# A change to a kernel

A Trainium2 kernel in Tile. Each change is traced through the code before it is run; then its result is given, and at the end why.

## The inputs

From the reference program:

~~~python
D_MODEL = 1024
BATCH = 1
SEQ = 256
DEPTH = 2
MIX_WIDTH = D_MODEL
POOL_WIDTH = D_MODEL // 2
POOL_WINDOWS = (2, 4, 8, 16)
POOL_GROUPS = len(POOL_WINDOWS)
POOL_GC = POOL_WIDTH // POOL_GROUPS
HEAD_DIM = 64
NSA_HEADS = (MIX_WIDTH - POOL_WIDTH) // HEAD_DIM
KV_GROUPS = 2
HEADS_PER_GROUP = NSA_HEADS // KV_GROUPS
N_BRANCH = 3
CMP_LEN = 32
CMP_STRIDE = 16
SEL_LEN = 64
SEL_TOPN = 16
WINDOW = 512
Q_BLOCK = 128
D_FF = 4 * D_MODEL
ROPE_THETA = 10000.0
EPS = 1e-6
NEG = -1e30
FORCED_SCORE = 1e4
Q_COLS = NSA_HEADS * HEAD_DIM
KV_COLS = KV_GROUPS * HEAD_DIM
GATE_COLS = NSA_HEADS * N_BRANCH
IN_COLS = POOL_WIDTH + Q_COLS + 2 * N_BRANCH * KV_COLS + GATE_COLS
kernel_name = "hybrid_pool_nsa_adaln_trunk"
_drawn_inputs = setup_inputs
def setup_inputs(seed: int = 0) -> dict:
    key = jax.random.key(seed)
    ks = jax.random.split(key, 20)
    f32 = jnp.float32
    L, D = DEPTH, D_MODEL
    nrm = lambda k, shape, s: jax.random.normal(k, shape, f32) * s
    return {
        "x": nrm(ks[0], (BATCH, SEQ, D), 1.0),
        "c": nrm(ks[1], (BATCH, D), 1.0),
        "w_mod": nrm(ks[2], (L, D, 6 * D), 0.5 * D ** -0.5),
        "b_mod": nrm(ks[3], (L, 6 * D), 0.01),
        "norm1": 1.0 + nrm(ks[4], (L, D), 0.05),
        "norm2": 1.0 + nrm(ks[5], (L, D), 0.05),
        "w_in": nrm(ks[6], (L, D, IN_COLS), D ** -0.5),
        "pool_w": nrm(ks[7], (L, POOL_GROUPS, POOL_GC, POOL_GC), POOL_GC ** -0.5),
        "pool_scale": 0.5 + nrm(ks[8], (L, POOL_WIDTH), 0.1),
        "q_norm": 1.0 + nrm(ks[9], (L, HEAD_DIM), 0.05),
        "k_norm": 1.0 + nrm(ks[10], (L, N_BRANCH, HEAD_DIM), 0.05),
        "cmp_pe": nrm(ks[11], (L, 2, CMP_LEN, HEAD_DIM), 0.5),
        "cmp_w1": nrm(ks[12], (L, 2, CMP_LEN * HEAD_DIM, HEAD_DIM), (CMP_LEN * HEAD_DIM) ** -0.5),
        "cmp_w2": nrm(ks[13], (L, 2, HEAD_DIM, HEAD_DIM), HEAD_DIM ** -0.5),
        "w_out": nrm(ks[14], (L, MIX_WIDTH, D), MIX_WIDTH ** -0.5),
        "w_ff1": nrm(ks[15], (L, D, D_FF), D ** -0.5),
        "w_ff2": nrm(ks[16], (L, D_FF, D), D_FF ** -0.5),
    }
def setup_inputs(seed=0):
    import zlib
    import numpy as np
    out = dict(_drawn_inputs(seed))
    spreads = {}
    factors = {'norm1': 6.2, 'q_norm': 8.0, 'k_norm': 8.0}
    for name, (base, spread) in spreads.items():
        noise = np.random.default_rng([zlib.crc32(name.encode()), seed]).standard_normal(out[name].shape)
        drawn = base * np.exp(spread * noise) if base else spread * noise
        out[name] = __import__('jax').numpy.asarray(drawn.astype(out[name].dtype))
    for name, factor in factors.items():
        out[name] = (out[name] * factor).astype(out[name].dtype)
    return out
~~~

## The kernel

This version passes the check below. Lines that stand in the diff are not repeated here, as marked.

~~~python
import math
from contextlib import ExitStack
import numpy as np
import concourse.bass as bass
import concourse.tile as tile
from concourse import mybir
from concourse._compat import with_exitstack
F32 = mybir.dt.float32
F32R = mybir.dt.float32r
BF16 = mybir.dt.bfloat16
AF = mybir.ActivationFunctionType
ALU = mybir.AluOpType
AX = mybir.AxisListType
L, D, S, P = 2, 1024, 256, 128
NT = S // P
KD = D // P
DFF = 4096
KF = DFF // P
# ... lines 19 to 29 stand in the diff
    return ap.bitcast(F32)
@with_exitstack
def trunk(ctx: ExitStack, tc: tile.TileContext, ins, out):
    nc = tc.nc
    V, A, G, T, SP = nc.vector, nc.scalar, nc.gpsimd, nc.tensor, nc.sync
    const = ctx.enter_context(tc.tile_pool(name="const", bufs=1))
    state = ctx.enter_context(tc.tile_pool(name="state", bufs=1))
    wraw = ctx.enter_context(tc.tile_pool(name="wraw", bufs=6))
    wsp = ctx.enter_context(tc.tile_pool(name="wsp", bufs=5))
    small = ctx.enter_context(tc.tile_pool(name="small", bufs=2))
    ps = ctx.enter_context(tc.tile_pool(name="ps", bufs=2, space=bass.MemoryType.PSUM))
    def bank(tag, bufs, name):
        return ps.tile([P, 512], F32, tag=tag, bufs=bufs, name=name)
    def acc_bank(name):
        return bank("acc", 2, name)
    def s_bank(name):
        return bank("s", 4, name)
    def t_bank(name):
        return bank("t", 2, name)
    ident = const.tile([P, P], F32, name="ident")
    SP.dma_start(ident, ins["ident"])
    ccol = const.tile([P, KD], F32, name="ccol")
    SP.dma_start(ccol, ins["c"])
    vec = const.tile([P, L, NV], F32, name="vec")
    SP.dma_start(vec, ins["vec"])
    xT = state.tile([P, KD, S], F32, name="xT")
    SP.dma_start(xT, ins["x"])
    ones = const.tile([P, 2], F32, name="ones")
    V.memset(ones, 1.0)
    mhalf = const.tile([P, 12], F32, name="mhalf")
    V.memset(mhalf, -0.5)
    ce = const.tile([P, KD], F32, name="ce")
    A.activation(ce, ccol, AF.Exp, scale=-1.0)
    V.tensor_scalar(ce, ce, 1.0, None, op0=ALU.add)
    V.reciprocal(ce, ce)
    V.tensor_mul(ce, ce, ccol)
    cb = const.tile([P, D], F32, name="cb")
    for h in range(2):
        pc = t_bank("pc")
        for k in range(4):
            T.matmul(pc[:, k * P:(k + 1) * P], ce[:, 4 * h + k:4 * h + k + 1].to_broadcast([P, P]), ident,
                     start=True, stop=True)
        A.copy(cb[:, h * 512:(h + 1) * 512], pc)
    mod = const.tile([P, L, 48], F32, name="mod")
    def mod_block(l, b):
        w = wraw.tile([P, NA], F32, tag="raw", name="wm")
        SP.dma_start(w[:, :D], ins["w_mod"][l, b])
        V.scalar_tensor_tensor(w[:, :D], w[:, :D], 1.0, cb, op0=ALU.mult, op1=ALU.mult,
                               accum_out=mod[:, l, b:b + 1])
# ... lines 79 to 86 stand in the diff
        hi = wsp.tile([P, NA], F32R, tag="hi", name="hi")
        lo = wsp.tile([P, NA], F32R, tag="lo", name="lo")
        A.copy(hi[:, :n], w[:, :n])
        V.tensor_tensor(lo[:, :n], w[:, :n], raw(hi[:, :n]), op=ALU.subtract)
        return hi[:, :n], lo[:, :n]
    def mm3(o, lhs, rhs, start, stop, **kw):
        T.matmul(o, lhs[0], rhs[0], start=start, stop=False, **kw)
        T.matmul(o, lhs[0], rhs[1], start=False, stop=False, **kw)
        T.matmul(o, lhs[1], rhs[0], start=False, stop=stop, **kw)
    def sumsq_chunk(acc, k):
        sq = small.tile([P, S], F32, tag="sq", name="sq")
        A.activation(sq, xT[:, k], AF.Square)
        if k == 0:
            G.tensor_copy(acc, sq)
        elif k < KD - 1:
            G.tensor_add(acc, acc, sq)
        return sq
    def rnorm(acc, sq):
        pss = t_bank("pss")
        for t in range(NT):
            ts = slice(t * P, (t + 1) * P)
            T.matmul(pss[:, 2 * t:2 * t + 2], acc[:, ts], ones, start=True, stop=False)
            T.matmul(pss[:, 2 * t:2 * t + 2], sq[:, ts], ones, start=False, stop=True)
        v = small.tile([P, 2], F32, tag="v", name="v")
        V.tensor_scalar(v, pss[:, 0:4:2], 1.0 / D, EPS, op0=ALU.mult, op1=ALU.add)
        r = small.tile([P, 2], F32, tag="r", name="r")
        G.tensor_tensor(r, v, mhalf[:, :2], op=ALU.pow)
        pr = t_bank("pr")
        for t in range(NT):
            T.matmul(pr[:, t * P:(t + 1) * P], r[:, t:t + 1].to_broadcast([P, P]), ident, start=True, stop=True)
# ... lines 117 to 134 stand in the diff
        sq = sumsq_chunk(acc0, k)
    rb = rnorm(acc0, sq)
    late = {}
    def late_consts():
# ... lines 139 to 145 stand in the diff
        late["identb"] = const.tile([P, P], BF16, name="identb")
# ... lines 147 to 176 stand in the diff
            ca = rp.tile([P, NT, 3, HD], F32, name="ca")
            sb = rp.tile([P, NT, 3, HD], F32, name="sb")
            for t in range(NT):
                for tab, src, go in ((ca, cosT, 0), (sb, sinT, 3)):
                    G.tensor_mul(tab[:, t], src[:, t], gain[:, l, go:go + 3])
            def by_type(a):
                return ((a[:, :8].unsqueeze(1), 0, 1, 8), (a[:, 8:].rearrange("p (y h) d -> p y h d", y=2), 1, 2, 2))
            def mul_tab(o, a, tab, c):
# ... lines 185 to 211 stand in the diff
                            sb[:, t], slice(32 * h, 32 * h + 32))
# ... lines 213 to 239 stand in the diff
            SP.dma_start(w2, ins["cmp_w2"][l])
# ... lines 241 to 250 stand in the diff
            for m in range(16):
                T.matmul(ph[:, :62], w1[:, m], tb[:, m], start=(m == 0), stop=(m == 15))
            cx = ap.tile([P, 30], F32, name="cx")
            for kv in range(2):
                hs = slice(kv * HD, (kv + 1) * HD)
                V.tensor_copy(cx[hs], ph[hs, 30 * kv:30 * kv + 30])
                V.tensor_scalar(cx[hs], cx[hs], ph[hs, 60 + kv:61 + kv], None, op0=ALU.add)
            cy = ap.tile([P, 30], F32, name="cy")
            A.activation(cy, cx, AF.Exp, scale=-1.0)
            V.tensor_scalar(cy, cy, 1.0, None, op0=ALU.add)
            V.reciprocal(cy, cy)
            V.tensor_mul(cy, cy, cx)
            pkv = t_bank("pkv")
            T.matmul(pkv[:30, :P], cy, w2, start=True, stop=True)
            kv_s = ap.tile([30, 2, HD], F32, name="kvs")
            V.tensor_copy(kv_s, pkv[:30, :P].rearrange("p (a d) -> p a d", a=2))
            kq = ap.tile([30, HD], F32, name="kq")
            kss = ap.tile([30, 1], F32, name="kss")
            A.activation(kq, kv_s[:, 0], AF.Square, accum_out=kss)
            V.tensor_scalar(kss, kss, 1.0 / HD, EPS, op0=ALU.mult, op1=ALU.add)
            krs = ap.tile([30, 1], F32, name="krs")
            G.tensor_tensor(krs, kss, mhalf[:30, :1], op=ALU.pow)
            ck = ap.tile([30, 2, HD], F32, name="ck")
            V.tensor_mul(ck, late["cmpc"], late["cmpg"][:, l])
            kn = ap.tile([30, HD], F32, name="kn")
            V.tensor_scalar(kn, kv_s[:, 0], krs, None, op0=ALU.mult)
            kr = ap.tile([30, HD], F32, name="kr")
            for h in range(2):
                V.tensor_mul(kr[:, 32 * h:32 * h + 32], kn[:, 32 - 32 * h:64 - 32 * h], ck[:, 1, 32 * h:32 * h + 32])
            V.tensor_mul(kn, kn, ck[:, 0])
            V.tensor_add(kn, kn, kr)
            kbd = ap.tile([30, 2, HD], F32, name="kbd")
            for g in range(2):
                V.tensor_scalar(kbd[:, g], kn, late["half"][:, g:g + 1], None, op0=ALU.mult)
            pkc = t_bank("pkc")
            T.transpose(pkc[:, :30], kbd.rearrange("p g d -> p (g d)"), ident[:30, :30])
            kcT = ap.tile([P, 30], F32, name="kcT")
            V.tensor_copy(kcT, pkc[:, :30])
            pv = t_bank("pv")
            T.matmul(pv[:120, :HD], late["rep"], kv_s[:, 1], start=True, stop=True)
            vrep = ap.tile([120, HD], F32, name="vrep")
            V.tensor_copy(vrep, pv[:120, :HD])
            bv = ap.tile([120, 8, HD], F32, name="bv")
            V.tensor_mul(bv, vrep.unsqueeze(1).to_broadcast([120, 8, HD]),
                         late["bmask"].unsqueeze(2).to_broadcast([120, 8, HD]))
            oc = []
            for t in range(NT):
                pc = t_bank("psc")
                for j in range(4):
                    T.matmul(pc[:, 30 * j:30 * j + 30], qT[:, j, t * P:(t + 1) * P], kcT, start=True, stop=True)
                sc = ab.tile([P, 8, NCMP], F32, tag="sc", name="sc")
                V.tensor_add(sc, pc[:, :120].rearrange("p (h n) -> p h n", n=NCMP),
                             late["cmask"][:, t, 0].unsqueeze(1).to_broadcast([P, 8, NCMP]))
                mx = ab.tile([P, 8], F32, tag="mx", name="mx")
                V.tensor_reduce(mx, sc, axis=AX.X, op=ALU.max)
                V.tensor_sub(sc, sc, mx.unsqueeze(2).to_broadcast([P, 8, NCMP]))
                A.activation(sc, sc, AF.Exp)
                sm = ab.tile([P, 8], F32, tag="sm", name="sm")
                V.tensor_reduce(sm, sc, axis=AX.X, op=ALU.add)
                V.reciprocal(sm, sm)
                V.tensor_mul(sm, sm, gate[:, t, 0:8])
                V.tensor_mul(sc, sc, sm.unsqueeze(2).to_broadcast([P, 8, NCMP]))
                V.tensor_mul(sc, sc, late["cmask"][:, t, 1].unsqueeze(1).to_broadcast([P, 8, NCMP]))
                pt = t_bank("pct")
                T.transpose(pt[:120, :P], sc.rearrange("p h n -> p (h n)"), ident)
                pT = ab.tile([120, P], F32, tag="pcT", name="pcT")
                V.tensor_copy(pT, pt[:120, :P])
                po = t_bank("poc")
                T.matmul(po, pT, bv.rearrange("p h d -> p (h d)"), start=True, stop=True)
                o = ap.tile([P, 512], F32, name=f"oc{t}")
                A.copy(o, po)
                oc.append(o)
            def attend(t):
                po = [s_bank(f"po{b}") for b in range(2)]
                nk = t + 1
                sums = ap.tile([P, 2, 8], F32, name=f"sums{t}")
                for j in range(4):
                    for g in range(2):
                        hd = 2 * j + g
                        gs = slice(g * HD, (g + 1) * HD)
                        sc = s_bank("sc")
                        n = nk * P
                        s3 = sc[:, :2 * n].rearrange("p (b k) -> p b k", b=2)
                        for kb in range(nk):
                            ks = slice(kb * P, (kb + 1) * P)
                            T.matmul(s3[:, :, ks], qT[gs, j, t * P:(t + 1) * P], kT[gs, :, ks],
                                     start=True, stop=kb < t)
                        T.matmul(s3[:, :, t * P:], late["identb"],
                                 late["diagb"].unsqueeze(1).to_broadcast([P, 2, P]), start=False, stop=True)
                        nm = ab.tile([P, 2], F32, tag="nm", bufs=3, name="nm")
                        V.tensor_reduce(nm, s3, axis=AX.X, op=ALU.max, negate=True)
                        p = ab.tile([P, 2, S], F32, tag="p", bufs=3, name="p")
                        for b in range(2):
                            A.activation(p[:, b, :n], s3[:, b], AF.Exp, bias=nm[:, b:b + 1],
                                         accum_out=sums[:, b, hd:hd + 1])
                        pt = t_bank("pt")
                        for b in range(2):
                            for kb in range(nk):
                                i = b * nk + kb
                                T.transpose(pt[:, i * P:(i + 1) * P], p[:, b, kb * P:(kb + 1) * P], ident)
                        pT = ab.tile([P, 4, P], F32, tag="pT", bufs=3, name="pT")
# ... lines 352 to 360 stand in the diff
                for b in range(2):
                    tmp = ab.tile([P, 8, HD], F32, tag="ot", name="ot")
                    V.tensor_mul(tmp, po[b].rearrange("p (h d) -> p h d", d=HD),
                                 co[:, b].unsqueeze(2).to_broadcast([P, 8, HD]))
                    V.tensor_add(oc[t], oc[t], tmp.rearrange("p h d -> p (h d)"))
                pt = t_bank("pot")
                for j in range(4):
# ... lines 368 to 404 stand in the diff
                    for n2 in range(2):
                        n = 2 * nb + n2
# ... lines 407 to 444 stand in the diff
                    hi, lo = load_split(ins["w_ff2"][l, n, b], D)
                    for k in range(8):
                        ws = slice(k * P, (k + 1) * P)
# ... lines 448 to 466 stand in the diff
    inv = f(10000.0) ** (-np.arange(half, dtype=f) * f(2.0) / f(HD))
    def rot(pos):
        ang = pos.astype(f)[:, None] * inv[None, :]
        c, s = np.cos(ang), np.sin(ang)
        return np.concatenate([c, c], 1).astype(f), np.concatenate([-s, s], 1).astype(f)
    c, s = rot(np.arange(S))
    scale = f(1.0 / math.sqrt(HD))
    by_tok = lambda a: np.ascontiguousarray(a.reshape(NT, P, *a.shape[1:]).swapaxes(0, 1))
    cos = by_tok(np.stack([c * scale, c, c], 1))
    sin = by_tok(np.stack([s * scale, s, s], 1))
    end = np.arange(NCMP) * 16 + 31
    cc, cs = rot(end)
    cmpc = np.tile(np.stack([cc, cs], 1), (2, 1, 1))
    vis = end[None, :] <= np.arange(S)[:, None]
    cmask = by_tok(np.stack([np.where(vis, 0, NEG), vis], 1).astype(f))
    diag = np.where(np.arange(P)[None, :] <= np.arange(P)[:, None], 0, NEG).astype(f)
    hf = np.zeros((30, 2), f)
    hf[:15, 0] = 1
    hf[15:, 1] = 1
# ... lines 486 to 492 stand in the diff
    i = {k: np.asarray(v) for k, v in i.items()}
    o = {}
    o["x"] = i["x"][0].T.reshape(KD, P, S).swapaxes(0, 1)
    o["c"] = i["c"][0].reshape(KD, P).T
    order = [1, 0, 2, 4, 3, 5]
    wm = i["w_mod"].reshape(L, D, 6, KD, P)[:, :, order]
    o["w_mod"] = wm.transpose(0, 2, 3, 4, 1).reshape(L, 48, P, D)
    bm = i["b_mod"].reshape(L, 6, KD, P)[:, order].reshape(L, 48, P)
    o["vec"] = np.concatenate([bm, i["norm1"].reshape(L, KD, P), i["norm2"].reshape(L, KD, P),
                               i["pool_scale"].reshape(L, 4, P)], 1).transpose(2, 0, 1)
    w = i["w_in"]
    u, q, kv, gt = w[..., :512], w[..., 512:1024], w[..., 1024:1792], w[..., 1792:]
    q = q.reshape(L, D, 2, 4, HD).swapaxes(2, 3).reshape(L, D, 512)
    kv = kv.reshape(L, D, 2, 3, P)
    gt = gt.reshape(L, D, 2, 4, 3).transpose(0, 1, 4, 3, 2).reshape(L, D, 24)
    o["w_a"] = np.concatenate([q, kv[:, :, 0, 1], kv[:, :, 0, 2], kv[:, :, 1, 1], kv[:, :, 1, 2], gt],
                              -1).reshape(L, KD, P, NA)
    wb = np.concatenate([u, kv[:, :, 0, 0], kv[:, :, 1, 0]], -1)
    o["w_b"] = wb.reshape(L, KD, P, 6, P).transpose(0, 3, 2, 1, 4).reshape(L, 6, P, D)
    o["pool_w"] = i["pool_w"].transpose(0, 2, 1, 3)
    sw = lambda a: np.concatenate([a[..., 32:], a[..., :32]], -1)
    g = np.concatenate([i["q_norm"][:, None], i["k_norm"][:, 1:]], 1)
    g = np.concatenate([g, sw(g)], 1)
    o["gain"] = np.broadcast_to(g[None], (P, L, 6, HD))
    kc = i["k_norm"][:, 0]
    o["cmpg"] = np.broadcast_to(np.stack([kc, sw(kc)], 1)[None], (30, L, 2, HD))
    w1 = i["cmp_w1"].reshape(L, 2, 16, P, HD)
    o["cmp_w1"] = w1.transpose(0, 3, 2, 1, 4).reshape(L, P, 16, P)
    w2 = np.zeros((L, 2, HD, 2, HD), i["cmp_w2"].dtype)
    for a in range(2):
        w2[:, a, :, a] = i["cmp_w2"][:, a]
    o["cmp_w2"] = w2.reshape(L, P, P)
    o["cmp_pe"] = i["cmp_pe"].reshape(L, 2, 16, P).transpose(0, 3, 2, 1)
    wo = i["w_out"]
    nsa = wo[:, 512:].reshape(L, 2, 4, HD, D).swapaxes(1, 2).reshape(L, 512, D)
    wo = np.concatenate([wo[:, :512], nsa], 1).reshape(L, 2, 4, P, 4, 2, P)
    o["w_out"] = wo.transpose(0, 1, 4, 3, 2, 5, 6).reshape(L, 2, 4, P, D)
    o["w_ff1"] = i["w_ff1"].reshape(L, KD, P, KF, P).transpose(0, 3, 2, 1, 4).reshape(L, KF, P, D)
    o["w_ff2"] = i["w_ff2"].reshape(L, 4, 8, P, KD, P).transpose(0, 4, 1, 3, 2, 5).reshape(L, KD, 4, P, D)
    return o
def kernel(**inputs):
    import concourse.bacc as _bacc
    from concourse.bass_utils import run_bass_kernel_spmd as _run
    nc = _bacc.Bacc("TRN2", target_bir_lowering=False, num_devices=1)
    arrays, args = {}, {}
    for name, a in {**_layout(inputs), **_tables()}.items():
        a = np.ascontiguousarray(a)
        arrays[f"in_{name}"] = a
        args[name] = nc.dram_tensor(f"in_{name}", a.shape, mybir.dt.from_np(a.dtype), kind="ExternalInput").ap()
    out = nc.dram_tensor("out_0", (P, KD, S), F32, kind="ExternalOutput").ap()
    with tile.TileContext(nc) as tc:
        trunk(tc, args, out)
    r = _run(nc, [arrays], core_ids=[0])
    got = r.results[0]["out_0"]
    return np.ascontiguousarray(np.asarray(got).transpose(2, 1, 0).reshape(1, S, D))
~~~

## The check

Each version is built for the chip and then run in the instruction-level simulator with its race detector on. The run must end, and the outputs must be finite and agree with the reference within bounds. A version can fail by a data race, a semaphore race, a deadlock, NaN or inf, wrong values, a read of memory that it has not written, or a refusal by the build. The simulator fills memory that was never written with NaN and refuses most reads of bytes that still belong to an earlier tile. Tile gives a tile its slot at its first write; tiles of one tag take their slots in the order in which the code first writes them, while other ready work may be reordered; a deadlock over slots is found when the kernel is built. The race detector takes semaphore waits and drains, with what follows from them, as order. Queue order serves between TensorE's matmuls and transposes, except in the row-tile case below; on another engine it does not order a compute instruction's write after an earlier compute instruction's read, whatever the distance. It also counts as data races, when nothing orders them, two engines on one PSUM bank and 32-partition quadrant, reads included; two matmuls from different row tiles of one tiling mode into one bank and quadrant; and two Pool instructions in which different Q7 cores both read or both write the same 16 partitions, the cores being counted from each operand's start partition. A wait on an engine's compute instruction covers its earlier compute instructions. Most reads of SBUF or PSUM bytes last written under another tensor's name are refused, padding included.

## Change 1, to the kernel above

~~~diff
--- before.py
+++ after.py
@@ -19,11 +19,12 @@
 HD = 64
 NCMP = 15
 NA = 1048
-AG = (350, 350, 348)
+AG = (512, 256, 280)
 EPS = 1e-6
 NEG = -1e30
 WINDOWS = (2, 4, 8, 16)
 PAD = 16
+EARLY_FF = 4
 NV = 48 + 8 + 8 + 4
 O_SC1, O_SH1, O_G1, O_SC2, O_SH2, O_G2 = 0, 8, 16, 24, 32, 40
 def raw(ap):
@@ -79,8 +80,9 @@
     def mod_bias(l, o, n):
         V.tensor_add(mod[:, l, o:o + n], mod[:, l, o:o + n], vec[:, l, o:o + n])
     def mod_scale(l, o, n, norm_o):
-        V.scalar_tensor_tensor(mod[:, l, o:o + n], mod[:, l, o:o + n], 1.0, vec[:, l, norm_o:norm_o + n],
-                               op0=ALU.add, op1=ALU.mult)
+        m = mod[:, l, o:o + n]
+        V.scalar_tensor_tensor(m, m, 1.0, vec[:, l, o:o + n], op0=ALU.add, op1=ALU.add)
+        V.tensor_mul(m, m, vec[:, l, norm_o:norm_o + n])
     def load_split(src, n):
         w = wraw.tile([P, NA], F32, tag="raw", name="w")
         SP.dma_start(w[:, :n], src)
@@ -117,18 +119,26 @@
         rb = small.tile([P, S], F32, tag="rb", name="rb")
         A.copy(rb, pr[:, :S])
         return rb
-    def modulate(l, rb, k, o_sc, o_sh):
-        t = small.tile([P, S], F32, tag="mt", name="mt")
-        V.tensor_mul(t, xT[:, k], rb)
-        f = small.tile([P, S], F32, tag="mf", name="mf")
-        V.tensor_scalar(f, t, mod[:, l, o_sc + k:o_sc + k + 1], mod[:, l, o_sh + k:o_sh + k + 1],
-                        op0=ALU.mult, op1=ALU.add)
-        A.copy(hT[0][:, k], f)
-        V.tensor_tensor(hT[1][:, k], f, raw(hT[0][:, k]), op=ALU.subtract)
-    hT = [state.tile([P, KD, S], F32R, name=f"h{i}") for i in range(2)]
-    yT = [state.tile([P, KD, S], F32R, name=f"y{i}") for i in range(2)]
-    def hpair(k, sl=slice(0, S)):
-        return hT[0][:, k, sl], hT[1][:, k, sl]
+    H0, H1 = ([state.tile([P, KD, S + 2], F32R, name=f"h{b}{i}") for i in range(2)] for b in range(2))
+    def pair(h, k, sl=slice(0, S)):
+        return h[0][:, k, sl], h[1][:, k, sl]
+    def modulate(h, l, rb, k, o_sc, o_sh, eng=V):
+        t = small.tile([P, S], F32, tag="mt", bufs=3, name="mt")
+        eng.scalar_tensor_tensor(t, xT[:, k], mod[:, l, o_sc + k:o_sc + k + 1], rb, op0=ALU.mult, op1=ALU.mult)
+        sh = mod[:, l, o_sh + k:o_sh + k + 1]
+        hi, lo = pair(h, k)
+        A.activation(hi, t, AF.Identity, bias=sh)
+        V.scalar_tensor_tensor(lo, t, sh, raw(hi), op0=ALU.add, op1=ALU.subtract)
+    def scaled(h, l, k, o_sc):
+        sc = mod[:, l, o_sc + k:o_sc + k + 1]
+        hi, lo = pair(h, k)
+        A.activation(hi, xT[:, k], AF.Copy, scale=sc)
+        V.scalar_tensor_tensor(lo, xT[:, k], sc, raw(hi), op0=ALU.mult, op1=ALU.subtract)
+    def shift_cols(h, l, o_sh):
+        sh = mod[:, l, o_sh:o_sh + KD].unsqueeze(2).to_broadcast([P, KD, 2])
+        hi, lo = h[0][:, :, S:], h[1][:, :, S:]
+        V.tensor_copy(hi, sh)
+        V.tensor_tensor(lo, sh, raw(hi), op=ALU.subtract)
     acc0 = state.tile([P, S], F32, name="accq")
     sq = None
     for k in range(KD):
@@ -139,7 +149,7 @@
         for n, shape in (("cos", [P, NT, 3, HD]), ("sin", [P, NT, 3, HD]), ("gain", [P, L, 6, HD]),
                          ("cmpc", [30, 2, HD]), ("cmpg", [30, L, 2, HD]), ("cmask", [P, NT, 2, NCMP]),
                          ("diag", [P, P]), ("half", [30, 2]), ("rep", [30, 120]), ("bmask", [120, 8]),
-                         ("icount", [P, 4, S])):
+                         ("icount", [P, 4, PAD])):
             t = const.tile(shape, F32, name=n)
             SP.dma_start(t, ins[n])
             late[n] = t
@@ -147,30 +157,57 @@
         V.tensor_copy(late["identb"], ident)
         late["diagb"] = const.tile([P, P], BF16, name="diagb")
         V.tensor_copy(late["diagb"], late["diag"])
+    def project(h, l, n, cols):
+        hi, lo = load_split(ins["w_b"][l, n], D)
+        acc = acc_bank("pb")
+        for k in range(KD):
+            ws = slice(k * P, (k + 1) * P)
+            mm3(acc[:, :cols], (hi[:, ws], lo[:, ws]), pair(h, k, slice(0, cols)), k == 0, k == KD - 1)
+        return acc
+    def norm_late(src, rb, o):
+        t = small.tile([P, S], F32, tag="mt", bufs=3, name="nl")
+        V.tensor_mul(t, src[:, :S], rb)
+        A.activation(o, t, AF.Identity, bias=src[:, S:S + 1])
     for l in range(L):
+        first = l == 0
+        att = ExitStack()
+        ap = att.enter_context(tc.tile_pool(name=f"att{l}", bufs=1))
+        u = ap.tile([P, 4, PAD + S], F32, name="u")
+        G.memset(u[:, :, :PAD], 0.0)
+        kvT = ap.tile([P, 2, S], F32, name="kvT")
+        early = []
+        if not first:
+            rb = rnorm(acc0, sq)
+            for n, o in ((4, kvT[:, 0]), (5, kvT[:, 1]), (3, u[:, 3, PAD:])):
+                acc = project(H0, l, n, S + 2)
+                r0 = ap.tile([P, S + 2], F32, name=f"early{n}")
+                A.copy(r0, acc[:, :S + 2])
+                early.append((r0, o))
+            for k in range(KD):
+                modulate(H1, l, rb, k, O_SC1, O_SH1)
+            for r0, o in early:
+                norm_late(r0, rb, o)
         pa = {}
         for t in range(NT):
             for g in range(3):
                 pa[t, g] = s_bank("pa") if 3 * t + g < 4 else acc_bank("pa")
         for k in range(KD):
-            if l == 0:
+            if first:
                 mod_block(l, O_SC1 + k)
+                mod_scale(l, O_SC1 + k, 1, 48 + k)
                 mod_block(l, O_SH1 + k)
-                mod_bias(l, O_SC1 + k, 1)
                 mod_bias(l, O_SH1 + k, 1)
-                mod_scale(l, O_SC1 + k, 1, 48 + k)
-            modulate(l, rb, k, O_SC1, O_SH1)
+                modulate(H1, l, rb, k, O_SC1, O_SH1, eng=G)
             hi, lo = load_split(ins["w_a"][l, k], NA)
             for t in range(NT):
                 c0 = 0
                 for g, n in enumerate(AG):
-                    mm3(pa[t, g][:, :n], hpair(k, slice(t * P, (t + 1) * P)),
+                    mm3(pa[t, g][:, :n], pair(H1, k, slice(t * P, (t + 1) * P)),
                         (hi[:, c0:c0 + n], lo[:, c0:c0 + n]), k == 0, k == KD - 1)
                     c0 += n
-        if l == 0:
+        if first:
             late_consts()
-        with ExitStack() as att:
-            ap = att.enter_context(tc.tile_pool(name=f"att{l}", bufs=1))
+        with att:
             cosT, sinT, gain = late["cos"], late["sin"], late["gain"]
             rope = ExitStack()
             rp = rope.enter_context(tc.tile_pool(name=f"rope{l}", bufs=1))
@@ -185,27 +222,24 @@
                 for (oo, t0, ny, nh), (aa, *_) in zip(by_type(o), by_type(a)):
                     tt = tab[:, t0:t0 + ny, c].unsqueeze(2)
                     V.tensor_mul(oo, aa, tt.to_broadcast([P, ny, nh, tt.shape[-1]]))
-            qkv, qT, kT = [], None, None
             qT = ap.tile([P, 4, S], F32, name="qT")
             kT = ap.tile([P, 2, S], F32, name="kT")
             gate = ap.tile([P, NT, 24], F32, name="gate")
+            vs = []
+            heads = lambda a: a.rearrange("p (h d) -> p h d", d=HD)
             for t in range(NT):
-                x = ap.tile([P, NA], F32, name=f"qkv{t}")
-                qkv.append(x)
-                c0 = 0
-                for g, n in enumerate(AG):
-                    A.copy(x[:, c0:c0 + n], pa[t, g][:, :n])
-                    c0 += n
-                sq = rp.tile([P, 768], F32, tag="w0", bufs=2, name="sqk")
-                A.activation(sq, x[:, :768], AF.Square)
+                pq, pk, pv = (pa[t, g] for g in range(3))
+                sq = rp.tile([P, 12, HD], F32, tag="w0", bufs=2, name="sqk")
+                A.activation(sq[:, :8], heads(pq), AF.Square)
+                A.activation(sq[:, 8:], heads(pk[:, :256]), AF.Square)
                 ss = rp.tile([P, 12], F32, tag="ss", bufs=2, name="ss")
-                V.tensor_reduce(ss, sq.rearrange("p (h d) -> p h d", d=HD), axis=AX.X, op=ALU.add)
+                V.tensor_reduce(ss, sq, axis=AX.X, op=ALU.add)
                 V.tensor_scalar(ss, ss, 1.0 / HD, EPS, op0=ALU.mult, op1=ALU.add)
                 rs = rp.tile([P, 12], F32, tag="rs", bufs=2, name="rs")
                 G.tensor_tensor(rs, ss, mhalf, op=ALU.pow)
                 n1 = rp.tile([P, 12, HD], F32, tag="w1", bufs=2, name="n1")
-                V.tensor_mul(n1, x[:, :768].rearrange("p (h d) -> p h d", d=HD),
-                             rs.unsqueeze(2).to_broadcast([P, 12, HD]))
+                V.tensor_mul(n1[:, :8], heads(pq), rs[:, :8].unsqueeze(2).to_broadcast([P, 8, HD]))
+                V.tensor_mul(n1[:, 8:], heads(pk[:, :256]), rs[:, 8:].unsqueeze(2).to_broadcast([P, 4, HD]))
                 n2 = rp.tile([P, 12, HD], F32, tag="w0", bufs=2, name="n2")
                 for h in range(2):
                     mul_tab(n2[:, :, 32 * h:32 * h + 32], n1[:, :, 32 - 32 * h:64 - 32 * h],
@@ -213,27 +247,23 @@
                 mul_tab(n1, n1, ca[:, t], slice(0, HD))
                 V.tensor_add(n1, n1, n2)
                 nf = n1.rearrange("p h d -> p (h d)")
-                pq = t_bank("pq")
+                tq = t_bank("tq")
                 for j in range(4):
-                    T.transpose(pq[:, j * P:(j + 1) * P], nf[:, j * P:(j + 1) * P], ident)
-                V.tensor_copy(qT[:, :, t * P:(t + 1) * P], pq.rearrange("p (j s) -> p j s", j=4))
-                pk = t_bank("pk")
+                    T.transpose(tq[:, j * P:(j + 1) * P], nf[:, j * P:(j + 1) * P], ident)
+                A.copy(qT[:, :, t * P:(t + 1) * P], tq.rearrange("p (j s) -> p j s", j=4))
+                tk = t_bank("tk")
                 for j in range(2):
-                    T.transpose(pk[:, j * P:(j + 1) * P], nf[:, (4 + j) * P:(5 + j) * P], ident)
-                V.tensor_copy(kT[:, :, t * P:(t + 1) * P], pk[:, :256].rearrange("p (j s) -> p j s", j=2))
+                    T.transpose(tk[:, j * P:(j + 1) * P], nf[:, (4 + j) * P:(5 + j) * P], ident)
+                A.copy(kT[:, :, t * P:(t + 1) * P], tk[:, :256].rearrange("p (j s) -> p j s", j=2))
+                v = ap.tile([P, 256], F32, name=f"v{t}")
+                A.copy(v, pv[:, :256])
+                vs.append(v)
                 ge = rp.tile([P, 24], F32, tag="ge", bufs=2, name="ge")
-                A.activation(ge, x[:, 1024:1048], AF.Exp, scale=-1.0)
+                A.activation(ge, pv[:, 256:280], AF.Exp, scale=-1.0)
                 V.tensor_scalar(ge, ge, 1.0, None, op0=ALU.add)
                 V.reciprocal(gate[:, t], ge)
             rope.close()
             ab = att.enter_context(tc.tile_pool(name=f"atb{l}", bufs=2))
-            def proj_b(n):
-                hi, lo = load_split(ins["w_b"][l, n], D)
-                acc = acc_bank("pb")
-                for k in range(KD):
-                    ws = slice(k * P, (k + 1) * P)
-                    mm3(acc[:, :S], (hi[:, ws], lo[:, ws]), hpair(k), k == 0, k == KD - 1)
-                return acc
             w1 = ap.tile([P, 16, P], F32, name="w1")
             SP.dma_start(w1, ins["cmp_w1"][l])
             w2 = ap.tile([P, P], F32, name="w2")
@@ -241,10 +271,11 @@
             tb = ap.tile([P, 16, 62], F32, name="tb")
             SP.dma_start(tb[:, :, 60:62], ins["cmp_pe"][l])
             for kv in range(2):
-                acc = proj_b(4 + kv)
+                if first:
+                    A.copy(kvT[:, kv], project(H1, l, 4 + kv, S)[:, :S])
                 for g in range(2):
                     for par in range(2):
-                        src = acc[g * HD:(g + 1) * HD, par:par + 1]
+                        src = kvT[g * HD:(g + 1) * HD, kv, par:par + 1]
                         src = bass.AP(tensor=src.tensor, offset=src.offset, ap=[src.ap[0], [2, 16], [16, NCMP]])
                         A.copy(tb[par * HD:(par + 1) * HD, :, 30 * kv + 15 * g:30 * kv + 15 * g + 15], src)
             ph = t_bank("ph")
@@ -352,9 +383,9 @@
                         A.copy(pT[:, :2 * nk].rearrange("p a q -> p (a q)"), pt[:, :2 * n])
                         for b in range(2):
                             for kb in range(nk):
-                                v0 = 768 + P * b + HD * g
+                                v0 = P * b + HD * g
                                 T.matmul(po[b][:, hd * HD:(hd + 1) * HD], pT[:, b * nk + kb],
-                                         qkv[kb][:, v0:v0 + HD], start=(kb == 0), stop=(kb == nk - 1))
+                                         vs[kb][:, v0:v0 + HD], start=(kb == 0), stop=(kb == nk - 1))
                 co = ab.tile([P, 2, 8], F32, tag="co", name="co")
                 V.reciprocal(co, sums)
                 V.tensor_mul(co, co, gate[:, t, 8:24].rearrange("p (b h) -> p b h", b=2))
@@ -368,37 +399,43 @@
                     T.transpose(pt[:, j * P:(j + 1) * P], oc[t][:, j * P:(j + 1) * P], ident)
                 p3 = pt.rearrange("p (j s) -> p j s", j=4)
                 ts = slice(t * P, (t + 1) * P)
-                A.copy(yT[0][:, 4:8, ts], p3)
-                V.tensor_tensor(yT[1][:, 4:8, ts], p3, raw(yT[0][:, 4:8, ts]), op=ALU.subtract)
+                A.copy(H0[0][:, 4:8, ts], p3)
+                V.tensor_tensor(H0[1][:, 4:8, ts], p3, raw(H0[0][:, 4:8, ts]), op=ALU.subtract)
             attend(0)
-            for k in range(KD):
-                mod_block(l, O_G1 + k) if l == 0 else None
+            if first:
+                for k in range(KD):
+                    mod_block(l, O_G1 + k)
+                mod_bias(l, O_G1, KD)
             attend(1)
             pw = ap.tile([P, 4, P], F32, name="pw")
             SP.dma_start(pw, ins["pool_w"][l])
-            u = ap.tile([P, 4, PAD + S], F32, name="u")
-            G.memset(u[:, :, :PAD], 0.0)
-            for g in range(4):
-                acc = proj_b(g)
-                A.copy(u[:, g, PAD:], acc[:, :S])
-            w = [ap.tile([P, 4, PAD + S], F32, name=f"win{i}") for i in range(2)]
-            src, n = u, PAD + S
-            for lev in range(4):
-                d = 1 << lev
-                dst = w[lev % 2]
-                lo_c = 2 * d - 1
-                G.tensor_add(dst[:, lev:, lo_c:], src[:, lev:, lo_c:], src[:, lev:, lo_c - d:n - d])
-                pooled = dst[:, lev, PAD:]
-                G.tensor_mul(pooled, pooled, late["icount"][:, lev])
-                G.tensor_sub(pooled, pooled, u[:, lev, PAD:])
+            for g in (3, 2, 1, 0):
+                ug = u[:, g]
+                if first or g < 3:
+                    A.copy(ug[:, PAD:], project(H1, l, g, S)[:, :S])
+                src = ug
+                for lev in range(g + 1):
+                    d = 1 << lev
+                    dst = ap.tile([P, PAD + S], F32, tag=f"win{lev % 2}", bufs=2, name="win")
+                    lo_c = 2 * d - 1
+                    G.tensor_add(dst[:, lo_c:], src[:, lo_c:], src[:, lo_c - d:PAD + S - d])
+                    src = dst
+                pooled = src[:, PAD:]
+                G.tensor_mul(pooled[:, :PAD], pooled[:, :PAD], late["icount"][:, g])
+                G.tensor_sub(pooled[:, :PAD], pooled[:, :PAD], ug[:, PAD:2 * PAD])
+                V.scalar_tensor_tensor(pooled[:, PAD:], pooled[:, PAD:], 1.0 / WINDOWS[g], ug[:, 2 * PAD:],
+                                       op0=ALU.mult, op1=ALU.subtract)
                 acc = acc_bank("py")
-                T.matmul(acc[:, :S], pw[:, lev], pooled, start=True, stop=True)
-                psc = vec[:, l, 64 + lev:65 + lev]
-                A.activation(yT[0][:, lev], acc[:, :S], AF.Copy, scale=psc)
-                V.scalar_tensor_tensor(yT[1][:, lev], acc[:, :S], psc, raw(yT[0][:, lev]),
-                                       op0=ALU.mult, op1=ALU.subtract)
-                src = dst
-            mod_bias(l, O_G1, 8)
+                T.matmul(acc[:, :S], pw[:, g], pooled, start=True, stop=True)
+                psc = vec[:, l, 64 + g:65 + g]
+                hi, lo = pair(H0, g)
+                A.activation(hi, acc[:, :S], AF.Copy, scale=psc)
+                V.scalar_tensor_tensor(lo, acc[:, :S], psc, raw(hi), op0=ALU.mult, op1=ALU.subtract)
+            if first:
+                for k in range(16):
+                    mod_block(l, O_SC2 + k)
+                mod_scale(l, O_SC2, KD, 56)
+                mod_bias(l, O_SH2, KD)
             for half in range(2):
                 for nb in range(4):
                     hi, lo = load_split(ins["w_out"][l, half, nb], D)
@@ -407,38 +444,49 @@
                         acc = acc_bank("pout")
                         for k in range(4):
                             ws = slice((k * 2 + n2) * P, (k * 2 + n2 + 1) * P)
-                            mm3(acc[:, :S], (hi[:, ws], lo[:, ws]),
-                                (yT[0][:, 4 * half + k], yT[1][:, 4 * half + k]), k == 0, k == 3)
+                            mm3(acc[:, :S], (hi[:, ws], lo[:, ws]), pair(H0, 4 * half + k), k == 0, k == 3)
                         V.scalar_tensor_tensor(xT[:, n], acc[:, :S], mod[:, l, O_G1 + n:O_G1 + n + 1], xT[:, n],
                                                op0=ALU.mult, op1=ALU.add)
                         if half:
+                            scaled(H1, l, n, O_SC2)
                             sq = sumsq_chunk(acc0, n)
-            if l == 0:
-                for k in range(16):
-                    mod_block(l, O_SC2 + k)
-            mod_bias(l, O_SC2, 16)
-            mod_scale(l, O_SC2, 8, 56)
+            shift_cols(H1, l, O_SH2)
         with ExitStack() as ff:
             fp = ff.enter_context(tc.tile_pool(name=f"ff{l}", bufs=1))
             fb = ff.enter_context(tc.tile_pool(name=f"fb{l}", bufs=2))
             aT = [fp.tile([P, KF, S], F32R, name=f"a{i}") for i in range(2)]
             rb = rnorm(acc0, sq)
             for k in range(KD):
-                modulate(l, rb, k, O_SC2, O_SH2)
+                modulate(H0, l, rb, k, O_SC2, O_SH2)
             for f in range(KF):
                 hi, lo = load_split(ins["w_ff1"][l, f], D)
                 acc = acc_bank("pf")
+                cols = S + 2 if f < EARLY_FF else S
                 for k in range(KD):
                     ws = slice(k * P, (k + 1) * P)
-                    mm3(acc[:, :S], (hi[:, ws], lo[:, ws]), hpair(k), k == 0, k == KD - 1)
-                r = fb.tile([P, S], F32, tag="r", name="r")
-                A.activation(r, acc[:, :S], AF.Relu)
+                    mm3(acc[:, :cols], (hi[:, ws], lo[:, ws]), pair(H1 if f < EARLY_FF else H0, k, slice(0, cols)),
+                        k == 0, k == KD - 1)
+                r = fb.tile([P, S], F32, tag="r", bufs=3, name="r")
+                if f < EARLY_FF:
+                    b = fb.tile([P, 1], F32, tag="b", name="b")
+                    V.tensor_copy(b, acc[:, S:S + 1])
+                    V.tensor_mul(r, acc[:, :S], rb)
+                    A.activation(r, r, AF.Relu, bias=b)
+                else:
+                    A.activation(r, acc[:, :S], AF.Relu)
                 V.tensor_mul(r, r, r)
                 A.copy(aT[0][:, f], r)
                 V.tensor_tensor(aT[1][:, f], r, raw(aT[0][:, f]), op=ALU.subtract)
-                if f % 4 == 3:
+                if first and f % 4 == 3:
                     mod_block(l, O_G2 + f // 4)
-            mod_bias(l, O_G2, 8)
+                elif l + 1 < L and f % 2:
+                    mod_block(l + 1, f // 2)
+            if first:
+                mod_bias(l, O_G2, KD)
+            if l + 1 < L:
+                mod_scale(l + 1, O_SC1, KD, 48)
+                mod_bias(l + 1, O_SH1, KD)
+                shift_cols(H0, l + 1, O_SH1)
             for n in range(KD):
                 acc = acc_bank("pg")
                 for b in range(4):
@@ -448,19 +496,19 @@
                         f = 8 * b + k
                         mm3(acc[:, :S], (hi[:, ws], lo[:, ws]), (aT[0][:, f], aT[1][:, f]), f == 0, f == KF - 1)
                     if l + 1 < L:
-                        mod_block(l + 1, 4 * n + b)
+                        mod_block(l + 1, 16 + 4 * n + b)
                 V.scalar_tensor_tensor(xT[:, n], acc[:, :S], mod[:, l, O_G2 + n:O_G2 + n + 1], xT[:, n],
                                        op0=ALU.mult, op1=ALU.add)
                 if l + 1 < L:
+                    scaled(H0, l + 1, n, O_SC1)
                     sq = sumsq_chunk(acc0, n)
                 else:
                     SP.dma_start(out[:, n], xT[:, n])
             if l + 1 < L:
-                for b in range(32, 40):
-                    mod_block(l + 1, b)
-                mod_bias(l + 1, O_SC1, 16)
-                mod_scale(l + 1, O_SC1, 8, 48)
-                rb = rnorm(acc0, sq)
+                mod_bias(l + 1, O_G1, KD)
+                mod_scale(l + 1, O_SC2, KD, 56)
+                mod_bias(l + 1, O_SH2, KD)
+                mod_bias(l + 1, O_G2, KD)
 def _tables():
     f = np.float32
     half = HD // 2
@@ -486,7 +534,7 @@
     rep = np.tile(np.eye(30, dtype=f), (1, 4))
     bmask = np.kron(np.eye(8, dtype=f), np.ones((15, 1), f))
     cnt = np.minimum(np.arange(S)[None, :] + 1, np.array(WINDOWS)[:, None]).astype(f)
-    icount = np.broadcast_to((f(1) / cnt)[None], (P, 4, S))
+    icount = np.broadcast_to((f(1) / cnt[:, :PAD])[None], (P, 4, PAD))
     return dict(cos=cos, sin=sin, cmpc=cmpc, cmask=cmask, diag=diag, half=hf, rep=rep, bmask=bmask,
                 icount=icount, ident=np.eye(P, dtype=f))
 def _layout(i):
~~~

### Trace

Step 1. Hunks in order.
- `AG` becomes (512, 256, 280), sum 1048 = `NA`; new `EARLY_FF = 4`.
- `mod_scale` now adds the bias from `vec` itself, then multiplies by the norm.
- `modulate`: tag `mt` gets 3 slots, tag `mf` goes; `H0`, `H1` ([P, 8, 258] F32R pairs) replace `hT`, `yT`; new `scaled`, `shift_cols`.
- `icount` shrinks to [P, 4, 16].
- `project` and `norm_late` are added; `att{l}` is opened earlier; `u` moves there and `kvT` is new; layer 1 projects three blocks before its norm.
- The q/k/gate path reads the `pa` banks directly; `vs` replaces `qkv`.
- `tb` is filled from `kvT`.
- Pooling is done per group, with tags `win0`, `win1`, 2 slots each.
- `w_out` adds `scaled(H1, ...)`; the `mod_block` calls are regrouped.
- ff1 runs its first 4 blocks from `H1` with 258 columns and changes the `mod_block` schedule; ff2 uses blocks `16 + 4 * n + b`.
- The tail of the layer becomes bias and scale calls.

Step 2. PSUM widths. The group of 512 columns is 2048 bytes, exactly one bank; the 258 early columns are 1032 bytes. Tags hold 2 + 4 + 2 = 8 banks. `pa` takes four `s` and two `acc`. In layer 1 the three early `project` calls use `acc` first, and each is emptied by `A.copy(r0, acc[:, :S + 2])` before `pa[1, 1]` is first written. The `pa` banks are read by `Square`, `V.tensor_mul`, `A.copy(v, ...)` and the gate `Exp` before `attend` takes `s` banks. No slot cycle appears.

Step 3. Space. The four state tiles grow by 4 × 64 = 256 bytes a partition. `icount` falls by 3840, and `small` loses 2048 (`mf`) and gains 1024. In `att`, `qkv` (8384) leaves; `vs` (2048), `kvT` (2048) and the early tiles (3096) arrive; the windows go from 8704 to 4352. In `ff`, `r` adds 1024 and `b` a little. Every phase shrinks on balance.

Step 4. Is `G.scalar_tensor_tensor` in the first layer's `modulate` fed from PSUM, which GpSimd cannot reach? `t`, `xT` and `mod` are SBUF, and `rb` is the SBUF tile written by `A.copy(rb, pr[:, :S])`. The memory is legal. Whether the builder accepts this opcode on Pool, the Trainium skill does not say.

Step 5. Pool windows. At lev 0, `lo_c` = 1 and the source is columns 0 to 270 of `ug`, whose first 16 come from the memset. At lev 1, `lo_c` = 3, d = 2 and the read begins at 1, exactly where lev 0 began writing. At lev 3, `lo_c` = 15, d = 8 and the read begins at 7, written from 7 by lev 2. `pooled` starts at 16. For g = 3 the second `win0` tile takes the other slot; g = 2's first `win0` waits only for lev 0's tile, whose last reader was lev 1. The windows 2^(g+1) match `WINDOWS[g]`, and columns past 16 have a full count. The group of reads holds.

Step 6. `kvT` source pattern: offset par, steps 2 × 16 and 16 × 15, so the last column is 1 + 30 + 224 = 255, inside 256. In layer 0 it is filled by `A.copy(kvT[:, kv], project(...))`, in layer 1 by `norm_late`. Group 3 of `u` in layer 1 is likewise written by `norm_late`, matching `if first or g < 3`.

Step 7. Shift columns. `H1`'s columns 256 and 257 are written by `shift_cols(H1, l, O_SH2)` before ff1 reads 258 columns. `H0`'s are written by `shift_cols(H0, l + 1, O_SH1)` before the early `project` calls. That second write takes its values from `mod[:, 1, 8:16]`, so the writers of those columns must be listed.

Step 8. Layer 0's `mod` columns: SC1 and SH1 come in the `w_a` loop, G1 between the `attend` calls, 24 to 39 by `for k in range(16): mod_block(l, O_SC2 + k)`, G2 by `mod_block(l, O_G2 + f // 4)` at f = 3, 7, ..., 31. All 48 are written before use.

Step 9. Layer 1's columns. ff2 in layer 0 gives `16 + 4 * n + b`, n 0..7, b 0..3: columns 16 to 47. Columns 0 to 15 rest on ff1 alone, the `w_a` loop computing blocks only under `if first`. The code is `if first and f % 4 == 3: mod_block(l, O_G2 + f // 4)` followed by `elif l + 1 < L and f % 2: mod_block(l + 1, f // 2)`. Do the two conditions overlap? With l = 0, `first` is true:
- f = 1: 1 % 4 = 1, the elif runs, column 0.
- f = 3: 3 % 4 = 3, the first arm runs, `mod_block(0, 40)`; the elif is skipped, so column 1 is not made.
- f = 5: column 2. f = 7: first arm, column 3 skipped.
- f = 17: column 8. f = 29: column 14. f = 31: first arm, column 15 skipped.
Half the odd trips go to the first arm. Columns 1, 3, 5, ..., 15 of `mod[:, 1]` get no writer.

Step 10. Could another line cover them? With l = 1, `l + 1 < L` is 2 < 2, false, so the elif never runs there. The old tail `for b in range(32, 40)` is removed, and the old ff2 index `4 * n + b`, which began at 0, now begins at 16. `mod` has no memset. `mod_bias` and `mod_scale` read before they write. Nothing covers them.

Step 11. First read. After ff1 of layer 0, `mod_scale(l + 1, O_SC1, KD, 48)` runs `V.scalar_tensor_tensor(m, m, 1.0, ...)` with `m = mod[:, 1, 0:8]`, taking columns 1, 3, 5, 7 unwritten. `mod` is a `const` tile with one slot that lives throughout, so its bytes are never-written memory filled with NaN. `mod_bias(l + 1, O_SH1, KD)` does the same for 9, 11, 13, 15. If the read itself were let through, NaN would enter `H0`, layer 1 and the output.

Step 12. Remaining places. The new `mod_scale` gives (mod + 1 + bias) × norm, equal to the old pair of calls. `rnorm(acc0, sq)` at the start of layer 1 receives the `sq` of ff2's last chunk. `scaled(H1, ...)` writes follow the `H1` reads of `project`, and Tile orders such overlapping accesses.

Step 13. The unwritten `mod` columns are met on every schedule, at the first operation that reads layer 1's SC1 or SH1 columns. The uncertain Pool opcode of step 4 would come earlier, but nothing printed decides it. The forecast is a read of memory that was never written; NaN in the values is the same fault's consequence and the nearest alternative label.

Verdict before the run: it reads memory that it has not written, or goes out of bounds (chance of passing: 3 in 100).

### Result

The version was refused by the build.

~~~text
ValueError: I-168: Engine Pool is invalid for TensorScalarPtr instruction. Must be DVE. A scalar_tensor_tensor runs only on the Vector engine (DVE), and the compiler refuses the program. Use nc.vector.scalar_tensor_tensor
  line 592, in kernel: trunk(tc, args, out)
  line 200, in trunk: modulate(H1, l, rb, k, O_SC1, O_SH1, eng=G)
  line 127, in modulate: eng.scalar_tensor_tensor(t, xT[:, k], mod[:, l, o_sc + k:o_sc + k + 1], rb, op0=ALU.mult, op1=ALU.mult)
~~~

## Trying a fix

The message refuses `eng.scalar_tensor_tensor` in `modulate` on engine Pool: the operation becomes TensorScalarPtr, which runs only on DVE. The engine is Pool because the change's first-layer call passes `eng=G`; every other call takes the default `V`. Step 4 checked the memories and left this opcode open. Dropping the argument at that one call supplies the engine that the build demands and keeps the fused product. Behind it waits the fault of steps 9 to 11: at odd f with `f % 4 == 3` the first arm takes the trip and the `elif` is skipped, so columns 1, 3, ..., 15 of layer 1's `mod` are never written, yet `mod_scale` and `mod_bias` read them. The second condition has to be an independent `if`, so that the 16 odd trips fill columns 0 to 15.

~~~diff
--- before.py
+++ after.py
@@ -198,5 +198,5 @@
                 mod_block(l, O_SH1 + k)
                 mod_bias(l, O_SH1 + k, 1)
-                modulate(H1, l, rb, k, O_SC1, O_SH1, eng=G)
+                modulate(H1, l, rb, k, O_SC1, O_SH1)
             hi, lo = load_split(ins["w_a"][l, k], NA)
             for t in range(NT):
@@ -480,5 +480,5 @@
                 if first and f % 4 == 3:
                     mod_block(l, O_G2 + f // 4)
-                elif l + 1 < L and f % 2:
+                if l + 1 < L and f % 2:
                     mod_block(l + 1, f // 2)
             if first:
~~~

No `scalar_tensor_tensor` is left on Pool. Both ff1 schedules now run: f = 3, 7, ..., 31 gives layer 0's columns 40 to 47, and every odd f gives layer 1's columns 0 to 15, with ff2 supplying 16 to 47. The added blocks rotate through the six `raw` slots and take no new space. The remaining risk is a further build or value fault in the large change, such as the Identity activations or the early projections, hidden until now. Chance of passing: 83 in 100.

The patched version passed the check.

The run confirms that the version builds and passes with both faults mended; it was not run on a chip. The patch cures both, but neither edit was tested alone, so the pass does not single out the `if`. It gives up one part of the change: the first layer's `modulate` no longer puts its product on Pool. The parameter `eng=V` is left with no caller that sets it and can go.

## Why change 1 failed

The rule that decides the case comes from the build's message: a `scalar_tensor_tensor` is a Vector engine instruction, wherever its operands lie. Before the change `modulate` named `V` in its own lines, so no caller could send that work to Pool.

The second fault's rule is that an `elif` runs only where the arm before it did not. Before the change, layer 1's first 16 columns came from ff2's index `4 * n + b`, which began at 0 and stood under `if l + 1 < L` alone. No run showed this fault by itself; it rests on the recount of the code.

On a chip. The build refuses this version, so no program exists and nothing reaches a chip.

The trace in hindsight. Step 4 reached the deciding line, settled its memory and left the opcode open. Step 13 then admitted that it "would come earlier", yet ranked the unwritten columns first, in effect assuming acceptance. Its statement that they are "met on every schedule" and its forecast are false for this version, which the build refuses before anything runs.

The printed code gave a warning. In the printed lines before the change every `scalar_tensor_tensor` was issued on `V`, while `G` did only `memset`, a copy, add, multiply, subtract and `pow`. `eng=G` was the first printed use of that opcode on Pool, and a refusal by the build precedes every read at run time. That contrast marks the risk; the ban itself had to be known.

Steps 9 to 11 recount the writers correctly.

Step 3's "Every phase shrinks on balance" overlooks that `att` now opens before the `w_a` loop. The patched version met no space refusal.

To carry over. When a change moves an instruction to another engine through a parameter such as `eng=G`, check that the engine accepts that opcode, not only its operands' memory; a `scalar_tensor_tensor` is refused on Pool. Settle such a build question first, because a refusal comes before any fault that needs the program to run.
